# A change to a kernel

A Trainium2 kernel in raw Bass. Each change is traced through the code before it is run; then its result is given, and at the end why.

## The inputs

From the reference program:

~~~python
D_MODEL = 1024
BATCH = 1
SEQ = 512
DEPTH = 2
N_EVEN = (DEPTH + 1) // 2
N_ODD = DEPTH // 2
MLA_HEADS = 8
MLA_Q_RANK = 384
MLA_KV_RANK = 256
MLA_NOPE = 64
MLA_ROPE = 32
MLA_V = 64
MLA_QK = MLA_NOPE + MLA_ROPE
Q_BLOCK = 128
RET_HEADS = 8
RET_DK = 64
RET_DV = 64
RET_CHUNK = 128
RET_DECAY_BASE = 5.0
GLA_HEADS = 4
GLA_DK = 128
GLA_DV = 256
GLA_GATE_RANK = 16
GLA_TAU = 16.0
GLA_CHUNK = 64
D_FF = 2816
CONV_W = 3
ROPE_THETA = 10000.0
EPS = 1e-6
EVEN_SPLIT = (MLA_Q_RANK, MLA_KV_RANK, MLA_ROPE,
              RET_HEADS * RET_DK, RET_HEADS * RET_DK, RET_HEADS * RET_DV, RET_HEADS * RET_DV)
EVEN_IN = MLA_Q_RANK + MLA_KV_RANK + MLA_ROPE + 2 * RET_HEADS * RET_DK + 2 * RET_HEADS * RET_DV
EVEN_OUT = MLA_HEADS * MLA_V + RET_HEADS * RET_DV
ODD_SPLIT = (GLA_HEADS * GLA_DK, GLA_HEADS * GLA_DK, GLA_HEADS * GLA_DV, GLA_HEADS * GLA_DV,
             GLA_GATE_RANK, GLA_GATE_RANK)
ODD_OUT = GLA_HEADS * GLA_DV
D_MIX = D_MODEL
FOX_HEADS = 8
N_GROUPS = 4
def setup_inputs(seed=0):
    out = dict(first_inputs(seed))
    for name, value in second_inputs(seed + 1).items():
        if name != "x":
            out[name + "_2"] = value
    return out
def setup_inputs(seed=0):
    import zlib
    import numpy as np
    out = dict(_drawn_inputs(seed))
    spreads = {}
    factors = {'mla_q_norm': 8.0,
     'mla_kv_norm': 8.0,
     'mla_q_head_norm': 8.0,
     'mla_k_head_norm': 8.0,
     'ret_out_norm': 13.175,
     'gla_b_gate_fwd': 2.996,
     'gla_b_gate_bwd': 3.142,
     'gla_out_norm': 12.255,
     'ffn_conv_b': 2.75,
     's5_a_re_2': 64.0,
     's5_a_im_2': 31.928,
     's5_log_dt_2': 36.304,
     's5_b_re_2': 45.888,
     's5_b_im_2': 49.872,
     's5_c_re_2': 48.296,
     's5_c_im_2': 51.496,
     's5_b_glu_2': 200.0,
     'mlstm_conv_b_2': 48.455,
     'mlstm_i_bias_2': 64.0,
     'moe_b_group_2': 27.109,
     'moe_b_expert_2': 27.149,
     'ffn_norm': 4.205}
    for name, (base, spread) in spreads.items():
        noise = np.random.default_rng([zlib.crc32(name.encode()), seed]).standard_normal(out[name].shape)
        drawn = base * np.exp(spread * noise) if base else spread * noise
        out[name] = jnp.asarray(drawn.astype(out[name].dtype))
    for name, factor in factors.items():
        out[name] = (out[name] * factor).astype(out[name].dtype)
    return out
~~~

## The kernel

This version passes the check below. Parts that the changes do not touch are left out, as marked.

~~~python
from contextlib import ExitStack
import numpy as np
import concourse.bass as bass
from concourse import mybir
ALU = mybir.AluOpType
ACT = mybir.ActivationFunctionType
F32 = mybir.dt.float32
F16 = mybir.dt.float16
U32 = mybir.dt.uint32
I32 = mybir.dt.int32
AX = mybir.AxisListType.X
S = 512
D = 1024
KT = 8
# ... lines 15 to 24 left out
COL = {}
_n = 0
for _name, _w in (
    ("mix_even", 8), ("q_norm", 3), ("kv_norm", 2), ("qhn", 1), ("khn", 1), ("ret_norm", 4),
    ("th_f", 8), ("th_b", 8), ("mix_odd", 8), ("gb_f", 4), ("gb_b", 4), ("gla_norm", 8),
    ("ffn0", 8), ("ffn1", 8), ("cw0", 66), ("cw1", 66), ("cb0", 22), ("cb1", 22),
    ("lng", 32), ("lnb", 32), ("fox_fb", 1), ("a_re", 16), ("a_im", 16), ("log_dt", 16),
    ("s5_d", 4), ("b_glu", 4), ("mcw", 64), ("mcb", 16), ("ib", 1), ("fb", 1),
    ("mb0", 20), ("mb1", 20), ("inv64", 1), ("inv96", 1), ("eps6", 1), ("eps5", 1),
# ... lines 34 to 36 left out
    _n += _w
NCOL = _n
CST = {}
_n = 0
for _name, _w in (
    ("ident", 128), ("nident", 128), ("ones", 128), ("bd64", 128), ("rot64", 128), ("rot96", 128),
    ("maskn", 128), ("maskt", 128), ("mf", 128), ("mb", 128), ("causal", 128),
    ("oh", 64),
):
    CST[_name] = (_n, _w)
    _n += _w
# ... lines 48 to 58 stand in the diff
class Split:
    def __init__(self, hi, lo, ready, inv, t_inv):
        self.hi, self.lo, self.ready, self.inv, self.t_inv = hi, lo, ready, inv, t_inv
class Queues:
    def __init__(self, sem):
        self.make = sem
        self.q = {k: [] for k in ("pe", "act", "dve", "pool", "sp")}
        self.waited = {k: {} for k in self.q}
        self.last = {k: None for k in self.q}
        self.stage = 0
        self.fresh()
    def fresh(self):
        self.sem = {k: self.make(f"s_{k}{self.stage}") for k in ("pe", "act", "dve", "pool")}
        self.count = {k: 0 for k in self.sem}
        self.stage += 1
    def put(self, k, fn, after, sig=True):
        waits = []
        if k in ("act", "dve", "pool"):
            after = [*after, self.last[k]]
# ... lines 78 to 87 left out
        tok = None
        if sig:
            self.count[k] += 1
            tok = (self.sem[k], self.count[k])
            self.last[k] = tok
        self.q[k].append((waits, fn, (tok[0], 1) if sig else None))
        return tok
    def put_waits(self, k, pair, waits):
        for s, v in pair:
            if self.waited[k].get(id(s), 0) < v:
                self.waited[k][id(s)] = v
                waits.append((s, v))
    def dma(self, k, out, in_, sem, value, after=()):
        waits = []
        for t in after:
            if t is not None and self.waited[k].get(id(t[0]), 0) < t[1]:
                self.waited[k][id(t[0])] = t[1]
                waits.append(t)
        self.q[k].append((waits, lambda e: e.dma_start(out, in_), (sem, 16)))
        return (sem, value)
    def gather(self, out, table, rows, sem, value, *after):
        waits = []
        for t in after:
            if t is not None and self.waited["pool"].get(id(t[0]), 0) < t[1]:
                self.waited["pool"][id(t[0])] = t[1]
                waits.append(t)
        at = bass.IndirectOffsetOnAxis(rows, 0)
        self.q["pool"].append((waits, lambda e: e.indirect_dma_start(out, None, table, at), (sem, 16)))
        return (sem, value)
    def wait_all(self, k, after):
        self.q[k].append((list(after), None, None))
# ... lines 119 to 126 left out
    def tt(self, out, a, b, op, *after, eng="dve"):
        return self.put(eng, lambda e: e.tensor_tensor(out, a, b, op), after)
    def ts(self, out, a, s1, s2, op0, op1, *after, eng="dve"):
        if s2 is None:
            return self.put(eng, lambda e: e.tensor_scalar(out, a, s1, None, op0), after)
        return self.put(eng, lambda e: e.tensor_scalar(out, a, s1, s2, op0, op1), after)
    def stt(self, out, a, s, b, op0, op1, *after):
        return self.put("dve", lambda e: e.scalar_tensor_tensor(out, a, s, b, op0, op1), after)
    def scan(self, out, d0, d1, init, op0, op1, *after):
        return self.put("dve", lambda e: e.tensor_tensor_scan(out, d0, d1, init, op0, op1), after)
# ... lines 137 to 142 left out
    def cp(self, out, a, *after, eng="dve"):
        return self.put(eng, lambda e: e.tensor_copy(out, a), after)
    def cpred(self, out, mask, a, *after):
        return self.put("dve", lambda e: e.copy_predicated(out, mask, a), after)
    def memset(self, out, v, *after, eng="pool"):
        return self.put(eng, lambda e: e.memset(out, v), after)
    def act(self, out, a, f, *after, scale=1.0, bias=0.0, total=None):
        if total is not None:
            return self.put("act", lambda e: e.activation(out, a, f, bias=bias, scale=scale, accum_out=total), after)
        return self.put("act", lambda e: e.activation(out, a, f, bias=bias, scale=scale), after)
    def over_partitions(self, out, a, *after):
        return self.put("pool", lambda e: e.partition_all_reduce(out, a, 128, bass.bass_isa.ReduceOp.add), after)
    def mm(self, out, lhsT, rhs, start, stop, *after, sig=False, loose=False):
        return self.put("pe", lambda e: e.matmul(out, lhsT, rhs, start=start, stop=stop,
                                                 skip_group_check=loose), after, sig)
    def tr(self, out, a, ident, *after, sig=False):
        return self.put("pe", lambda e: e.transpose(out, a, ident), after, sig)
    def group(self, out, pairs, *after, start=True, stop=True, loose=False, each=None):
        t = None
        for i, (w, r) in enumerate(pairs):
            last = i == len(pairs) - 1
# ... lines 164 to 168 left out
class Build:
# ... lines 170 to 176 left out
    def col(self, name, i=0, p0=0, p1=128, n=1):
        a = COL[name][0] + i
        return self.cols[p0:p1, a:a + n]
    def cst(self, name, p=128, a=0, n=None):
        c, w = CST[name]
        n = w if n is None else n
        return self.csts[0:p, c + a:c + a + n]
# ... lines 184 to 186 left out
        self.T = self.sb("T", [128, NT, S])
        self.WK = self.T
        self.H = self.T[:, 42:50, :]
        self.AS = self.sb("AS", [128, 2 * KT, S], F16)
# ... lines 191 to 193 left out
        self.cols = self.sb("cols", [128, NCOL])
# ... lines 195 to 197 left out
        self.PB = [self.ctx.enter_context(nc.psum_tensor(f"PB{i}", [128, S], F32)) for i in range(8)]
# ... lines 199 to 207 left out
        self.fr = [()] * 8
# ... lines 209 to 216 left out
        self.raw_tok, self.raw_free, self.pe_done, self.evac, self.inv_tok = {}, {}, {}, {}, {}
        self.part_tok = {}
        self.at = 0
# ... lines 220 to 276 left out
        for _ in range(n):
# ... lines 278 to 285 left out
    def chunk(self, name, t0, t1, kt, act):
# ... lines 287 to 300 left out
    def side(self, name, out, *after):
        self.n_side += 1
        return self.p.dma("pool", out, self.ins[name], self.sem(f"dv{self.n_side}"), 16, after)
    def flat(self, t0, t1, n, p=128):
        return self.T[0:p, t0:t1, :].rearrange("p a b -> p (a b)")[:, 0:n]
    def barrier(self):
        p = self.p
        now = [p.last[k] for k in ("pe", "act", "dve", "pool") if p.last[k] is not None]
        for k in ("pe", "act", "dve", "pool"):
            p.wait_all(k, now)
        p.fresh()
        self.fr = [()] * 8
    def rstd(self, out, bank, n, eps, rows, *after):
        p = self.p
        t = p.act(out, bank, ACT.Ln, *after, scale=1.0 / n, bias=eps)
        return p.act(out, out, ACT.Exp, t, scale=-0.5)
    def norm_stat(self, src, n, bank, tmp, ready):
        p = self.p
        used = [(), ()]
        for i, a in enumerate(src):
            sq = tmp[i % 2]
# ... lines 322 to 326 left out
        self.fr[bank] = (t,)
# ... lines 328 to 348 left out
    def square_sum(self, i, a, *after):
        return self.p.act(self.junk[:, 0:S], a, ACT.Square, *after, total=self.small[:, 256 + i:257 + i])
# ... lines 351 to 356 left out
    def parts(self, tiles, ready=None, log2n=19, measured=None, after=None):
        p = self.p
        t = measured
        if measured is None:
            for i, a in enumerate(tiles):
                t = self.square_sum(i, a, *(ready[i:i + 1] if ready else ()))
        s, inv, t = self.scale_from(len(tiles), log2n, t)
        hi = [self.AS[:, i, :] for i in range(KT)]
        lo = [self.AS[:, KT + i, :] for i in range(KT)]
        got = []
        for i, a in enumerate(tiles):
            b = p.act(hi[i], a, ACT.Identity, t, after, scale=s)
            got.append(p.stt(lo[i], a, s, hi[i], ALU.mult, ALU.subtract, b))
        return Split(hi, lo, got, inv, t)
# ... lines 371 to 381 left out
    def layernorm(self, row):
        p, X, PB = self.p, self.X, self.PB
# ... lines 384 to 387 left out
        self.fr[0] = (mu,)
# ... lines 389 to 396 left out
        self.fr[1] = (t,)
# ... lines 398 to 400 left out
        self.barrier()
    def project(self, name, first, n_tiles, kt, act, banks, use, begin=None):
        p = self.p
        per = min(4, SLOT // (kt * 128))
        n = 0
        for t0 in range(first, first + n_tiles, per):
            t1 = min(t0 + per, first + n_tiles)
            i, wh, wl, sc, t_sc = self.chunk(name, t0, t1, kt, act)
            extra = begin(t0, t1, sc, t_sc) if begin else None
            t_w = self.part_tok[i]
            evac = []
            for t in range(t0, t1):
                b = banks[n % len(banks)]
                n += 1
                for k in range(kt):
                    w = wh[:, t - t0, k, :]
                    p.mm(self.PB[b][:, :], w, act.hi[k], k == 0, False, t_w, act.ready[k], *(self.fr[b] if k == 0 else ()))
                    p.mm(self.PB[b][:, :], w, act.lo[k], False, False)
                    m = p.mm(self.PB[b][:, :], wl[:, t - t0, k, :], act.hi[k], False, k == kt - 1, sig=k == kt - 1)
                self.pe_done[i] = m
                self.advance(9 if t1 - t0 == 1 else 3)
                self.fr[b] = use(t, b, (m, t_sc), sc, extra)
                evac += self.fr[b]
            self.evac[i] = evac
    def project_rows(self, name, first, n_tiles, act, banks, use):
        p = self.p
        n = 0
        for t0 in range(first, first + n_tiles, 4):
            i, wh, wl, sc, t_sc = self.chunk(name, t0, t0 + 4, KT, act)
            t_w = self.part_tok[i]
            evac = []
            for q in range(4):
                b = banks[n % len(banks)]
                n += 1
                out = self.PB[b][:, :].rearrange("p (a c) -> p a c", a=4)
                c = slice(128 * q, 128 * q + 128)
                for k in range(KT):
                    p.mm(out, act.hi[k][:, c], wh[:, :, k, :], k == 0, False, t_w, act.ready[k],
                         *(self.fr[b] if k == 0 else ()))
                    p.mm(out, act.hi[k][:, c], wl[:, :, k, :], False, False)
                    m = p.mm(out, act.lo[k][:, c], wh[:, :, k, :], False, k == KT - 1, sig=k == KT - 1)
                self.advance(3)
                self.fr[b] = use((t0 - first) // 4, q, b, (m, t_sc), sc)
                evac += self.fr[b]
            self.pe_done[i] = m
            self.evac[i] = evac
    def add_out(self, name, act, kt=KT, banks=(4, 5, 6, 7)):
        p, X = self.p, self.X
        def use(t, b, m, sc, extra):
            return (p.stt(X[:, t, :], self.PB[b][:, :], sc, X[:, t, :], ALU.mult, ALU.add, m),)
        self.project(name, 0, 8, kt, act, banks, use)
# ... lines 452 to 455 left out
    def log_sigmoid(self, z, dst, t1, t2, after):
        p = self.p
        a = p.act(t1, z, ACT.Abs, *after)
        a = p.act(t1, t1, ACT.Exp, a, scale=-1.0)
        a = p.act(t1, t1, ACT.Ln, a, bias=1.0)
        b = p.ts(t2, z, 0.0, None, ALU.min, None, *after)
        return p.tt(dst, t2, t1, ALU.subtract, a, b)
# ... lines 463 to 475 left out
    def even0(self):
        p, X, H, WK, PB = self.p, self.X, self.H, self.WK, self.PB
# ... lines 478 to 519 left out
        self.project("w_in_even", 12, 4, KT, act, (0, 1, 2, 3), rope_tile(rq, tmp[6:8]))
        self.project("w_in_even", 16, 4, KT, act, (0, 1, 2, 3), rope_tile(rk, tmp[6:8]))
# ... lines 522 to 524 left out
        wide = self.AS[:, :, :].rearrange("p a b -> p (a b)").bitcast(F32)
# ... lines 526 to 528 left out
        t_w = (p.dma("pool", wide[:, 0:2304], self.ins["w_uq"], self.sem("dmq"), 16, [t_act]),
# ... lines 530 to 539 left out
        self.barrier()
    def retention_tables(self):
        p, sm = self.p, self.small
# ... lines 543 to 552 left out
        flat, flatn = self.flat(34, 36, 896), self.flat(36, 38, 896)
# ... lines 554 to 559 left out
    def retention(self, rq, rk, rv, tables, ready, sq, t_sq, between):
        p, H, PB = self.p, self.H, self.PB
        lg, flat, flatn, t_tab = tables
# ... lines 563 to 567 left out
        sums, outs = {}, {}
# ... lines 569 to 573 left out
        def score(h, j):
            r0 = 64 * (h % 2)
# ... lines 576 to 585 left out
        def value(h, j):
            r0 = 64 * (h % 2)
# ... lines 588 to 598 left out
        def total(i):
            m = p.mm(PB[6][:, :], self.cst("bd64"), sq, True, True, *sums[i], *self.fr[6], sig=True)
            sums[i] = (m,)
            t = p.act(H[:, i, :], PB[6][:, :], ACT.Copy, m)
            self.fr[6] = (t,)
# ... lines 604 to 633 left out
    def mla(self, cq, ckv, kro, c96, s96, wq, wk, wv, t_w, t_kro, t_cq, t_ckv, ret_logs, ret_finish):
        p, H, WK, PB, sm = self.p, self.H, self.WK, self.PB, self.small
# ... lines 636 to 638 left out
        sq = [WK[:, 26, :], WK[:, 27, :]]
# ... lines 640 to 642 left out
        tr, rc = [WK[:, 16, :], WK[:, 17, :]], [WK[:, 18, :], WK[:, 19, :]]
# ... lines 644 to 650 left out
        t_k = t_one
        s_tok = [(), ()]
        n = [0]
        first = [True, True]
        held = []
        def squares(which, src, rows, lhsT, m):
            s = sq[n[0] % 2]
            t = p.act(s[0:rows, :], src, ACT.Square, m, *s_tok[n[0] % 2])
            held.append((which, s[0:rows, :], lhsT, t, n[0] % 2))
            n[0] += 1
            return t
        def add_up(last=False):
# ... lines 663 to 702 left out
        self.fr[4] = self.fr[5] = (t,)
        t_rs = t
        scale = 96.0 ** -0.5
# ... lines 706 to 752 left out
        def divide(h, m):
# ... lines 754 to 756 left out
            t = p.tt(H[o, h // 2, :], PB[b][o, :], rc[h % 2][o, :], ALU.mult, t)
            self.fr[b] = (t,)
            return t
        def nothing(*_):
# ... lines 761 to 769 left out
        for h in range(8):
# ... lines 771 to 781 left out
            if h > 0 and h % 2 == 0:
                self.square_sum(h // 2 - 1, H[:, h // 2 - 1, :], t)
# ... lines 784 to 792 left out
        return self.square_sum(3, H[:, 3, :], t)
    def ffn(self, layer):
        p, WK, PB = self.p, self.WK, self.PB
# ... lines 796 to 799 left out
        done, sums = [], []
        gate = {}
        def begin(t0, t1, sc, t_sc):
            i, w = t0 // 2, tap[(t0 // 4) % 2]
            c = COL[f"cw{layer}"][0]
            src = self.cols[:, c:c + 3 * FF].rearrange("p (j t) -> p j t", j=3)[:, :, i:i + 2]
            return w, p.ts(w, src, sc, None, ALU.mult, None, t_sc, *self.evac.get(self.at - 3, ()))
        def use(t, b, m, sc, extra):
            i = t // 2
            ps = PB[b]
            if t % 2 == 0:
                c = cv[i % 3]
                w = [extra[0][:, j, i % 2:i % 2 + 1] for j in range(3)]
                a = p.act(c, ps[:, :], ACT.Identity, m, extra[1], *(done[i - 3:i - 2] if i >= 3 else ()), scale=w[1],
                          bias=self.col(f"cb{layer}", i))
                a = p.stt(c[:, 1:S], ps[:, 0:S - 1], w[0], c[:, 1:S], ALU.mult, ALU.add, a)
                a = p.stt(c[:, 0:S - 1], ps[:, 1:S], w[2], c[:, 0:S - 1], ALU.mult, ALU.add, a)
                gate[i] = p.act(c, c, ACT.Silu, a)
                return (a,)
            d = p.stt(hid[i], ps[:, :], sc, cv[i % 3], ALU.mult, ALU.mult, m, gate[i])
            done.append(d)
            sums.append(p.act(self.junk[:, 0:S], hid[i], ACT.Square, d, total=self.small[:, 256 + i:257 + i]))
            return (d,)
        self.project(f"w_up{layer}", 0, 2 * FF, KT, act, (0, 1, 2, 3), use, begin)
        self.add_out(f"w_down{layer}", self.parts_in_place(1, FF, 20, sums[-1]), FF)
# ... lines 825 to 831 stand in the diff
        gv = WK[:, 8:16, :].rearrange("p (q a) b -> p q (a b)", q=4)
        gr = [WK[:, i, :] for i in range(16, 24)]
# ... lines 834 to 927 stand in the diff
            for d in range(2):
# ... lines 929 to 978 stand in the diff
        xs = [X[:, i, :] for i in range(KT)]
        fq = [WK[:, i, :] for i in range(0, 4)]
        fk = [WK[:, i, :] for i in range(4, 8)]
        vaug = WK[:, 8:16, :].rearrange("p a b -> p (a b)").rearrange("p (k h e) -> p k h e", k=4, h=8)
        u = [WK[:, i, :] for i in range(16, 20)]
        c = WK[0:8, 20, :]
        t1, t2, one = WK[0:8, 21, :], WK[0:8, 22, :], WK[0:8, 23, :]
        act = self.parts(xs, measured=t_in)
        t_v1 = p.memset(vaug, 1.0)
        t_one = p.memset(one, 1.0)
        wf = self.flat(33, 34, 64).rearrange("p (k e) -> p k e", k=8)
        tw = self.side("w_fox_f", self.flat(33, 34, 64))
# ... lines 991 to 993 left out
        self.project("w_in_even_2", 0, 4, KT, act, (0, 1, 2, 3),
                     lambda i, b, m, s_, x: (p.act(fq[i], PB[b][:, :], ACT.Identity, m, x, scale=qsc),), begin)
        m = p.group(PB[4][0:8, :], [(wf[:, k, :], xs[k]) for k in range(KT)], tw, *self.fr[4])
        t = p.ts(c, PB[4][0:8, :], self.col("fox_fb", 0, 0, 8), None, ALU.add, None, m)
        self.fr[4] = (t,)
        t = self.log_sigmoid(c, c, t1, t2, (t,))
        t_cum = p.scan(t1, one, c, 0.0, ALU.mult, ALU.add, t, t_one)
        cum = t1
        s5, s5_turn = self.s5_setup()
        self.project("w_in_even_2", 4, 4, KT, act, (0, 1, 2, 3),
                     lambda i, b, m, s_, x: (p.act(fk[i - 4], PB[b][:, :], ACT.Identity, m, scale=s_),))
        def use_v(n, k, b, m, s_):
            v = PB[b][:, :].rearrange("p (h e) -> p h e", h=8)
            t = p.act(vaug[:, k, 0:8:2, 0:64], v[:, 0:8:2, :], ACT.Identity, m, t_v1, scale=s_)
            return (p.act(vaug[:, k, 1:8:2, 64:128], v[:, 1:8:2, :], ACT.Identity, m, t_v1, scale=s_),)
        self.project_rows("w_in_even_2", 8, 4, act, (0, 1, 2, 3), use_v)
        s5_turn()
        self.project("w_in_even_2", 12, 4, KT, act, (0, 1, 2, 3),
                     lambda i, b, m, s_, x: (p.act(u[i - 12], PB[b][:, :], ACT.Identity, m, scale=s_),))
        self.barrier()
        self.fox_s5(fq, fk, vaug, cum, u, s5)
        self.barrier()
        ys = [H[:, 4 + i, :] for i in range(4)]
        for i in range(4):
            p.act(ys[i], ys[i], ACT.Gelu_apprx_tanh)
        for i in range(4):
            t = self.square_sum(i, ys[i])
        act = self.parts(ys, log2n=18, measured=t)
        gate = [WK[:, 20 + i, :] for i in range(4)]
        self.grow()
        def use(i, b, m, s_, extra):
            a = p.act(gate[i], PB[b][:, :], ACT.Sigmoid, m, scale=s_, bias=self.col("b_glu", i))
            t = p.tt(ys[i], ys[i], gate[i], ALU.mult, a, act.ready[3])
            self.square_sum(i, H[:, i, :])
            self.square_sum(4 + i, ys[i], t)
            return (a,)
        self.project("w_glu", 0, 4, 4, act, (0, 1, 2, 3), use)
        t = p.last["act"]
        weights = self.moe_weights(0)
        self.add_out("w_out_even_2", self.parts([H[:, i, :] for i in range(KT)], measured=t, after=self.pe_done[self.at - 1]))
        self.barrier()
        self.layernorm(0)
        return weights
    def s5_setup(self):
        p, WK, PB, sm = self.p, self.WK, self.PB, self.small
        br, bi = (self.flat(38 + i, 39 + i, 512).rearrange("p (s c) -> p s c", s=16) for i in range(2))
        tbr = self.side("s5_br", self.flat(38, 39, 512))
        tbi = self.side("s5_bi", self.flat(39, 40, 512))
        (dt, mag, th, k, r, cs, sn, nre, nim, den, zr, zi, f, t1) = (
            sm[:, 16 * i:16 * i + 16] for i in range(14))
        are, aim = self.col("a_re", n=16), self.col("a_im", n=16)
        M, A, SB = ALU.mult, ALU.add, ALU.subtract
        t = p.act(dt, self.col("log_dt", n=16), ACT.Exp)
        t = p.tt(mag, are, dt, M, t)
        t_mag = p.act(mag, mag, ACT.Exp, t)
# ... lines 1049 to 1051 left out
        t = p.stt(r, k, -C1, th, M, A)
        t = p.stt(r, k, -C2, r, M, A)
        t = p.stt(r, k, -C3, r, M, A)
        t = p.ts(r, r, PI_IN, -PI_IN, ALU.min, ALU.max)
        p.ts(f, r, 1.0 / TWO_PI, None, M, None)
        a = p.act(cs, r, ACT.Abs, t)
        a = p.act(cs, cs, ACT.Sin, a, scale=-1.0, bias=self.col("halfpi"))
# ... lines 1059 to 1074 left out
        v3 = lambda a: a.rearrange("p (s c) -> p s c", s=16)
        bbr, bbi, tx = (WK[:, i, :] for i in (40, 41, 24))
        bbrT, bbiT, T = (WK[:, i, :] for i in (35, 36, 37))
# ... lines 1078 to 1086 left out
        p.cp(T, ti, t, eng="pool")
        def turn():
            for b, src, dst, t in ((5, bbr, bbrT, t_r), (6, bbi, bbiT, t_i)):
                for q in range(4):
                    cc = slice(128 * q, 128 * q + 128)
# ... lines 1092 to 1094 left out
    def fox_s5(self, fq, fk, vaug, cum, u, system):
        p, H, WK, PB, sm = self.p, self.H, self.WK, self.PB, self.small
        M, A, SB = ALU.mult, ALU.add, ALU.subtract
        wide = self.AS[:, :, :].rearrange("p a b -> p (a b)").bitcast(F32).rearrange("p (t s) -> p t s", t=8)
# ... lines 1099 to 1118 left out
        def make(h):
            r0 = 64 * (h % 2)
            j = h % 2
            m = p.mm(PB[CB][:, :], fsel[:, 128 * h:128 * h + 128], cum, True, False, t_fs, *self.fr[CB], sig=True,
                     loose=True)
# ... lines 1124 to 1128 left out
        def score(h, i):
            b = bank()
            n = 128 * i + 128
            p.mm(PB[b][:, 0:n], qT[h % 2][0:97, 128 * i:n], kT[h % 2][0:97, 0:n], True, False, *ready[h], *self.fr[b],
                 loose=True)
# ... lines 1134 to 1142 left out
        def prob(h, i):
            b = bank()
            lo = 128 * i
            p.mm(PB[b][:, lo:S], kT[h % 2][0:97, lo:lo + 128], qT[h % 2][0:97, lo:S], True, False, *ready[h], *self.fr[b],
                 loose=True)
# ... lines 1148 to 1163 left out
        bbrT, bbiT, T, mag, f = system
# ... lines 1165 to 1216 left out
        def add(st):
# ... lines 1218 to 1286 left out
    def moe(self, layer, weights=None):
        p, X, T, PB, sm = self.p, self.X, self.T, self.PB, self.small
        NE, NB = 16, 23
# ... lines 1290 to 1306 left out
        tw = self.side(f"w_route{layer}", T[:, 47, 0:160])
# ... lines 1308 to 1343 left out
        num, tok = ni[:, 0:NE], ni[:, 32:36]
# ... lines 1345 to 1351 left out
        self.fr[7] = (t,)
        def wide(a, n=4):
# ... lines 1354 to 1374 left out
        gv, goh = top(gp)
# ... lines 1376 to 1386 left out
        one = [tile(4, 4, 4, wide=True) for _ in range(2)]
        both = tile(4, 16, wide=True)
# ... lines 1389 to 1394 left out
        flat = both.rearrange("p q e -> p (q e)")
# ... lines 1396 to 1408 left out
        more, end, far, one16 = (tile(16, wide=True) for _ in range(4))
# ... lines 1410 to 1419 left out
        at, over = tile(4, 16, wide=True), tile(4, 16, wide=True)
# ... lines 1421 to 1424 left out
        self.fr[6] = (t,)
        p.tt(at, at, over, A)
        pos, rel = tile(2, 4, wide=True), tile(8, wide=True)
        for a, ps in zip(pairs, (pos[:, 0, :], pos[:, 1, :])):
# ... lines 1429 to 1545 left out
        row = 2 * layer + 1
        lastm = p.last["pe"]
        first, sums = {}, []
# ... lines 1549 to 1584 left out
        self.barrier()
        return Split(hi, lo, got, inv, self.t_gain) if row < 3 else None
    def odd1(self, act):
        p, X, H, WK, PB, sm = self.p, self.X, self.H, self.WK, self.PB, self.small
# ... lines 1589 to 1593 left out
        wg = self.flat(41, 42, 512).rearrange("p (k e) -> p k e", k=8)
        tw = self.side("w_mgate", self.flat(41, 42, 512))
# ... lines 1596 to 1601 left out
        def conv(i, b, m, sc, extra):
            ps, c = PB[b], qk[i]
# ... lines 1604 to 1618 left out
        one = WK[0:8, 40, :]
# ... lines 1620 to 1622 left out
        self.fr[4] = (t, t_i)
# ... lines 1624 to 1634 left out
        self.barrier()
# ... lines 1636 to 1644 left out
        for h in range(8):
            mb = 6 + h % 2
# ... lines 1647 to 1672 left out
        for h in range(8):
            mb = 6 + h % 2
# ... lines 1675 to 1678 left out
        self.barrier()
        weights = self.moe_weights(1)
        self.add_out("w_out_odd_2", self.parts([H[:, i, :] for i in range(KT)], [None] * KT))
        self.barrier()
# ... lines 1683 to 1685 left out
    def finish(self):
# ... lines 1687 to 1691 left out
        with self.nc.Block() as block:
            @block.sync
            def _(e):
                p.run("sp", e)
            @block.tensor
            def _(e):
                p.run("pe", e)
            @block.scalar
            def _(e):
                p.run("act", e)
            @block.vector
            def _(e):
                p.run("dve", e)
            @block.gpsimd
            def _(e):
# ... lines 1707 to 1727 left out
def tiles_of(w, order=None):
    k, n = w.shape
    nt = -(-n // 128)
    out = np.zeros((k, nt * 128), w.dtype)
    out[:, :n] = w
    out = out.reshape(k // 128, 128, nt, 128).transpose(2, 1, 0, 3)
    return np.ascontiguousarray(out if order is None else out[order])
def pair_up(a, b):
    ta, tb = tiles_of(a), tiles_of(b)
# ... lines 1737 to 1740 left out
def constants():
    c = np.zeros((128, NCST), np.float32)
    def at(name):
# ... lines 1744 to 1757 left out
    at("maskn")[:] = np.where(i[None] > i[:, None], np.float32(-1e30), 0)
    at("maskt")[:] = np.where(i[:, None] > i[None], np.float32(-1e30), 0)
    same = i[:, None] // 64 == i[None] // 64
    at("mf")[:] = same & (i[:, None] <= i[None])
    at("mb")[:] = same & (i[:, None] > i[None])
    at("causal")[:] = i[:, None] <= i[None]
    for h in range(8):
        at("oh")[:, 8 * h + h] = 1
# ... lines 1766 to 1774 left out
def layout(**a):
# ... lines 1776 to 1778 left out
    out["xT"] = np.ascontiguousarray(a["x"][0].T)
# ... lines 1780 to 1782 left out
    cols = np.zeros((128, NCOL), f32)
    def put(name, v, i=0):
# ... lines 1785 to 1789 left out
        cols[:, c:c + n] = full.reshape(n, 128).T
# ... lines 1791 to 1796 left out
    for name, v, n in (("th_f", a["ret_theta_fwd"][0], 8), ("th_b", a["ret_theta_bwd"][0], 8)):
        cols[:, COL[name][0]:COL[name][0] + n] = v[None]
    put("mix_odd", a["mix_norm_odd"])
    put("gb_f", a["gla_b_gate_fwd"])
    put("gb_b", a["gla_b_gate_bwd"])
    put("gla_norm", a["gla_out_norm"])
    for l in range(2):
# ... lines 1804 to 1806 left out
        c = COL[f"mb{l}"][0]
        cols[:, c:c + 4] = a["moe_b_group_2"][l][None]
        cols[:, c + 4:c + 20] = a["moe_b_expert_2"][l].reshape(1, 16)
# ... lines 1810 to 1820 left out
    cols[32:40, COL["fb"][0]] = a["mlstm_f_bias_2"][0]
    inv32 = (f32(10000.0) ** (-np.arange(32, dtype=f32) / f32(32))).astype(f32)
    inv16 = (f32(10000.0) ** (-np.arange(16, dtype=f32) / f32(16))).astype(f32)
    cols[:, COL["inv64"][0]] = np.tile(inv32, 4)
    cols[64:96, COL["inv96"][0]] = np.tile(inv16, 2)
    cols[:, COL["eps6"][0]] = 1e-6
    cols[:, COL["eps5"][0]] = 1e-5
    cols[:, COL["halfpi"][0]] = np.pi / 2
    cols[:, COL["one"][0]] = 1
    out["cols"] = cols
    w = a["w_in_even"][0]
    cut = np.cumsum([0, 384, 256, 32, 512, 512, 512, 512])
    cq, ckv, kro, rq, rk, rv, rg = (w[:, cut[i]:cut[i + 1]] for i in range(7))
    out["w_in_even"] = np.concatenate([tiles_of(x) for x in (cq, kro, rv, rg, rq, rk, ckv)])
    out["w_uq"] = np.ascontiguousarray(a["mla_w_uq"][0].reshape(3, 128, 8, 96).transpose(1, 2, 0, 3)).reshape(128, -1)
# ... lines 1836 to 1842 stand in the diff
    out["w_gate"] = g.reshape(32, -1)
    out["w_out_odd"] = tiles_of(a["w_out_odd"][0])
    for l in range(2):
        up = a["ffn_w_up"][l]
        out[f"w_up{l}"] = pair_up(up[:, :2816], up[:, 2816:])
        out[f"w_down{l}"] = tiles_of(a["ffn_w_down"][l])
        wr = np.concatenate([a["moe_w_group_2"][l], a["moe_w_expert_2"][l].transpose(1, 0, 2).reshape(D, 16)], 1)
        out[f"w_route{l}"] = rows_of(wr).reshape(128, -1)
        up = np.concatenate([a["moe_w_gate_2"][l], a["moe_w_up_2"][l]], 2).reshape(16, 8, 128, 512)
        out[f"moe_up{l}"] = np.ascontiguousarray(up.transpose(0, 2, 1, 3)).reshape(16 * 128, 4096)
# ... lines 1853 to 1855 left out
    out["w_in_even_2"] = tiles_of(np.concatenate([w[:, 0:1536], w[:, 1544:2056]], 1))
# ... lines 1857 to 1867 left out
    out["w_glu"] = tiles_of(a["s5_w_glu_2"][0])
    out["w_out_even_2"] = tiles_of(a["even_w_out_2"][0])
    w = a["odd_w_in_2"][0]
    out["w_in_odd_2"] = tiles_of(w[:, :4096])
# ... lines 1872 to 1875 left out
    out["w_out_odd_2"] = tiles_of(a["odd_w_out_2"][0])
    return out
def kernel(**inputs):
# ... lines 1879 to 1887 left out
    return np.ascontiguousarray(r.results[0]["outT"].T)[None]
~~~

## The check

Each version is built for the chip and then run in the instruction-level simulator with its race detector on. The run must end, and the outputs must be finite and agree with the reference within bounds. A version can fail by a data race, a semaphore race, a deadlock, NaN or inf, wrong values, a read of memory that it has not written, or a refusal by the build. The simulator fills memory that was never written with NaN and refuses most reads of bytes that still belong to an earlier tile.

## Change 1, to the kernel above

~~~diff
--- before.py
+++ after.py
@@ -48,11 +48,11 @@
 NCST = _n
 WEIGHTS = (
     ("w_in_even", 22, 8), ("w_out_even", 8, 8), ("w_up0", 44, 8), ("w_down0", 8, 22),
-    ("w_in_odd", 25, 8), ("w_out_odd", 8, 8), ("w_up1", 44, 8), ("w_down1", 8, 22),
+    ("w_odd_qk", 8, 8), ("w_odd_a", 1, 8), ("w_odd_v", 16, 8), ("w_out_odd", 8, 8), ("w_up1", 44, 8), ("w_down1", 8, 22),
     ("w_in_even_2", 16, 8), ("w_glu", 4, 4), ("w_out_even_2", 8, 8), ("w_in_odd_2", 32, 8), ("w_out_odd_2", 8, 8),
 )
 PHASE_OF = {
-    "even0": ("w_in_even", "w_out_even"), "ffn0": ("w_up0", "w_down0"), "odd0": ("w_in_odd", "w_out_odd"),
+    "even0": ("w_in_even", "w_out_even"), "ffn0": ("w_up0", "w_down0"), "odd0": ("w_odd_qk", "w_odd_a", "w_odd_v", "w_out_odd"),
     "ffn1": ("w_up1", "w_down1"), "even1": ("w_in_even_2", "w_glu", "w_out_even_2"),
     "moe0": (), "odd1": ("w_in_odd_2", "w_out_odd_2"), "moe1": (),
 }
@@ -825,7 +825,6 @@
         self.barrier()
     def odd0(self):
         p, X, H, WK, PB, sm = self.p, self.X, self.H, self.WK, self.PB, self.small
-        hs = [H[:, i, :] for i in range(KT)]
         act = self.normed("mix_odd", 2, [WK[:, 36 + i, :] for i in range(3)])
         gq = [WK[:, i, :] for i in range(0, 4)]
         gk = [WK[:, i, :] for i in range(4, 8)]
@@ -834,94 +833,155 @@
         ga = WK[:, 24, :]
         sc = 128.0 ** -0.5
         qsc = [self.sc[:, 42:43]]
+        T = [WK[:, i, :] for i in range(25, 40)]
+        wide = self.AS[:, :, :].rearrange("p a b -> p (a b)").bitcast(F32).rearrange("p (t s) -> p t s", t=8)
+        wg = self.flat(40, 42, 1024, 32)
+        tw = self.side("w_gate", wg)
+        wg = wg.rearrange("p (d n) -> p d n", d=2)
         def begin(t0, t1, sc_, t_sc):
             return p.ts(qsc[0], sc_, sc, None, ALU.mult, None, t_sc)
-        self.project("w_in_odd", 0, 4, KT, act, (0, 1, 2, 3),
+        self.project("w_odd_qk", 0, 4, KT, act, (0, 1, 2, 3),
                      lambda i, b, m, s_, x: (p.act(gq[i], PB[b][:, :], ACT.Identity, m, x, scale=qsc[0]),), begin)
-        self.project("w_in_odd", 4, 4, KT, act, (0, 1, 2, 3),
+        self.project("w_odd_qk", 4, 4, KT, act, (0, 1, 2, 3),
                      lambda i, b, m, s_, x: (p.act(gk[i - 4], PB[b][:, :], ACT.Identity, m, scale=s_),))
-        self.project_rows("w_in_odd", 8, 8, act, (0, 1, 2, 3),
+        self.project("w_odd_a", 0, 1, KT, act, (0,),
+                     lambda i, b, m, s_, x: (p.act(ga, PB[b][:, :], ACT.Identity, m, scale=s_),))
+        t_ga = p.last["act"]
+        self.project_rows("w_odd_v", 0, 8, act, (0, 1, 2, 3),
                           lambda n, q, b, m, s_: (p.act(gv[:, q, 512 * n:512 * n + 512], PB[b][:, :], ACT.Identity, m,
                                                         scale=s_),))
-        self.project("w_in_odd", 16, 8, KT, act, (0, 1, 2, 3),
-                     lambda i, b, m, s_, x: (p.act(gr[i - 16], PB[b][:, :], ACT.Silu, m, scale=s_),))
-        self.project("w_in_odd", 24, 1, KT, act, (0,),
-                     lambda i, b, m, s_, x: (p.act(ga, PB[b][:, :], ACT.Identity, m, scale=s_),))
-        self.barrier()
-        wide = self.AS[:, :, :].rearrange("p a b -> p (a b)").bitcast(F32)[0:32, 0:1024]
-        tw = self.side("w_gate", wide)
-        wg = wide.rearrange("p (d n) -> p d n", d=2)
-        T = [WK[:, i, :] for i in range(25, 42)]
-        at = T[0:2]
-        chunk = T[2:4]
+        t_gv = p.last["act"]
+        ax, bb, qc = T[0:2], T[2:4], T[4:6]
+        at = [T[6:8], [wide[:, i, :] for i in (0, 1)]]
+        qb = [T[8:10], [wide[:, i, :] for i in (2, 3)]]
+        kc = [T[10:12], [wide[:, i, :] for i in (4, 5)]]
+        chunk, rr = T[12:14], T[14]
+        sst = [[wide[:, 6 + d, 256 * i:256 * i + 256] for i in range(2)] for d in range(2)]
+        dec = [[sm[:, 16 * e + 8 * d:16 * e + 8 * d + 8] for d in range(2)] for e in range(2)]
+        mask = [self.cst("mf").bitcast(U32), self.cst("mb").bitcast(U32)]
+        v3 = lambda a: a.rearrange("p (c t) -> p c t", t=64)
         for d in range(2):
-            p.memset(at[d], 0.0)
+            p.memset(at[0][d], 0.0)
             t = p.memset(chunk[d], 1.0)
             edge = 0 if d == 0 else 63
             t_c = p.memset(chunk[d][:, edge:S:64], 0.0, t)
-        ax, bb = T[4], T[5]
-        qc, kc, kd, qb = T[6], T[7], T[8], T[9:11]
-        kdn = T[11:13]
-        sst = [[T[13 + d][:, 256 * i:256 * i + 256] for i in range(2)] for d in range(2)]
-        sq, rr = T[15], T[16]
-        dec = [sm[:, 8 * d:8 * d + 8] for d in range(2)]
-        mask = [self.cst("mf").bitcast(U32), self.cst("mb").bitcast(U32)]
-        v3 = lambda a: a.rearrange("p (c t) -> p c t", t=64)
-        tail = ()
-        at_read = [(), ()]
-        kdn_read = [(), ()]
-        qb_read = [(), ()]
-        s_read = [(), ()]
-        kc_read = ()
-        kd_read = ()
-        for h in range(4):
-            heads = []
-            for d in range(2):
-                m = p.mm(PB[0][:, :], wg[:, d, 128 * h:128 * h + 128], ga[0:32, :], True, True, tw, *self.fr[0],
+        none = [(), ()]
+        bb_read, qc_read = list(none), list(none)
+        at_read, qb_read, kdn_read = ([list(none), list(none)] for _ in range(3))
+        done = {}
+        ZB, AB, TB, NB, SB_ = 4, 0, 1, 1, (2, 5)
+        obank = lambda h: (3, 4) if h % 2 == 0 else (6, 7)
+        def gates(h, zb, ab, tb):
+            e = h % 2
+            tok = [{}, {}]
+            D2 = range(2)
+            for d in D2:
+                k = tok[d]
+                m = p.mm(PB[zb][:, :], wg[:, d, 128 * h:128 * h + 128], ga[0:32, :], True, True, tw, t_ga, *self.fr[zb],
                          sig=True)
-                bias = self.col("gb_f" if d == 0 else "gb_b", h)
-                z = p.ts(bb, PB[0][:, :], bias, None, ALU.add, None, m)
-                self.fr[0] = (z,)
-                t = self.log_sigmoid(bb, bb, ax, qc, (z, *kc_read))
+                z = p.ts(bb[d], PB[zb][:, :], self.col("gb_f" if d == 0 else "gb_b", h), None, ALU.add, None, m, *bb_read[d])
+                self.fr[zb] = (z,)
+                k["min"] = p.ts(qc[d], bb[d], 0.0, None, ALU.min, None, *qc_read[d])
+                p.act(ax[d], bb[d], ACT.Abs, z)
+                p.act(ax[d], ax[d], ACT.Exp, scale=-1.0)
+            yield
+            for d in D2:
+                tok[d]["ln"] = p.act(ax[d], ax[d], ACT.Ln, bias=1.0)
+            yield
+            for d in D2:
+                k = tok[d]
+                p.tt(bb[d], qc[d], ax[d], ALU.subtract, k["ln"])
                 if d == 0:
-                    t = p.scan(ax, chunk[0], bb, 0.0, ALU.mult, ALU.add, t, t_c)
+                    k["b"] = p.scan(ax[d], chunk[0], bb[d], 0.0, ALU.mult, ALU.add, t_c)
                 else:
-                    t = p.scan(ax[:, ::-1], chunk[1][:, ::-1], bb[:, ::-1], 0.0, ALU.mult, ALU.add, t, t_c)
-                b3 = v3(ax)
-                mid, last = (32, 63) if d == 0 else (31, 0)
-                t_b = t
-                t = p.tt(v3(bb), b3, b3[:, :, mid:mid + 1].to_broadcast([128, 8, 64]), ALU.subtract, t_b)
-                a = p.act(qc, bb, ACT.Exp, t, scale=1.0 / 16)
-                a2 = p.act(kc, bb, ACT.Exp, t, scale=-1.0 / 16, *())
-                t_q = p.tt(qc, qc, gq[h], ALU.mult, a)
-                t_k = p.tt(kc, kc, gk[h], ALU.mult, a2)
-                a = p.act(qb[d], ax, ACT.Exp, t_b, *qb_read[d], scale=1.0 / 16)
-                t_qb = p.tt(qb[d], qb[d], gq[h], ALU.mult, a)
-                t = p.tt(v3(bb), b3[:, :, last:last + 1].to_broadcast([128, 8, 64]), b3, ALU.subtract, a2)
-                a = p.act(kd, bb, ACT.Exp, t, *kd_read, scale=1.0 / 16)
-                t_kd = p.tt(kd, kd, gk[h], ALU.mult, a)
-                t_dec = p.act(dec[d], b3[:, :, last:last + 1].rearrange("p c o -> p (c o)"), ACT.Exp, t_b, *s_read[d],
-                              scale=1.0 / 16)
+                    k["b"] = p.scan(ax[d][:, ::-1], chunk[1][:, ::-1], bb[d][:, ::-1], 0.0, ALU.mult, ALU.add, t_c)
+                mid = 32 if d == 0 else 31
+                b3 = v3(ax[d])
+                k["mid"] = p.tt(v3(bb[d]), b3, b3[:, :, mid:mid + 1].to_broadcast([128, 8, 64]), ALU.subtract)
+            yield
+            for d in D2:
+                k = tok[d]
+                b3 = v3(ax[d])
+                last = 63 if d == 0 else 0
+                k["q"] = p.act(qc[d], bb[d], ACT.Exp, k["mid"], scale=1.0 / 16)
+                k["k"] = p.act(kc[e][d], bb[d], ACT.Exp, *kdn_read[e][d], scale=-1.0 / 16)
+                k["qb"] = p.act(qb[e][d], ax[d], ACT.Exp, *qb_read[e][d], scale=1.0 / 16)
+                k["dec"] = p.act(dec[e][d], b3[:, :, last:last + 1].rearrange("p c o -> p (c o)"), ACT.Exp, scale=1.0 / 16)
+            yield
+            for d in D2:
+                k = tok[d]
+                b3 = v3(ax[d])
+                last = 63 if d == 0 else 0
+                k["far"] = p.tt(v3(bb[d]), b3[:, :, last:last + 1].to_broadcast([128, 8, 64]), b3, ALU.subtract, k["k"])
+                k["q"] = p.tt(qc[d], qc[d], gq[h], ALU.mult, k["q"])
+                k["k"] = p.tt(kc[e][d], kc[e][d], gk[h], ALU.mult)
+                k["kd"] = p.act(bb[d], bb[d], ACT.Exp, k["far"], scale=1.0 / 16)
+            yield
+            for d in D2:
+                k = tok[d]
+                k["kd"] = p.tt(bb[d], bb[d], gk[h], ALU.mult, k["kd"])
+                k["qb"] = p.tt(qb[e][d], qb[e][d], gq[h], ALU.mult, k["qb"])
                 for q in range(4):
                     c = slice(128 * q, 128 * q + 128)
-                    m = p.mm(PB[1][:, c], kc[:, c], qc[:, c], True, True, t_q, t_k, *(self.fr[1] if q == 0 else ()),
-                             sig=q == 3)
-                kc_read = (m,)
-                t_at = p.cpred(at[d].rearrange("p (q j) -> p q j", q=4),
-                               mask[d].unsqueeze(1).to_broadcast([128, 4, 128]),
-                               PB[1][:, :].rearrange("p (q j) -> p q j", q=4), m, *at_read[d])
-                self.fr[1] = (t_at,)
+                    m = p.mm(PB[ab][:, c], kc[e][d][:, c], qc[d][:, c], True, True, k["q"], k["k"],
+                             *(self.fr[ab] if q == 0 else ()), sig=q == 3)
+                qc_read[d] = (m,)
+                k["at"] = p.cpred(at[e][d].rearrange("p (q j) -> p q j", q=4),
+                                  mask[d].unsqueeze(1).to_broadcast([128, 4, 128]),
+                                  PB[ab][:, :].rearrange("p (q j) -> p q j", q=4), m, t_c, *at_read[e][d])
+                self.fr[ab] = (k["at"],)
+            yield
+            for d in D2:
+                k = tok[d]
                 for q in range(4):
                     c = slice(128 * q, 128 * q + 128)
-                    m = p.tr(PB[2][:, c], kd[:, c], self.cst("ident"), t_kd, *(self.fr[2] if q == 0 else ()),
+                    m = p.tr(PB[tb][:, c], bb[d][:, c], self.cst("ident"), k["kd"], *(self.fr[tb] if q == 0 else ()),
                              sig=q == 3)
-                kd_read = (m,)
-                t_kn = p.act(kdn[d], PB[2][:, :], ACT.Copy, m, *kdn_read[d])
-                self.fr[2] = (t_kn,)
-                heads.append((t_qb, t_dec, t_at, t_kn))
+                bb_read[d] = (m,)
+                k["kdn"] = p.act(kc[e][d], PB[tb][:, :], ACT.Copy, m)
+                self.fr[tb] = (k["kdn"],)
+            done[h] = tok
+            yield
+        g = gates(0, ZB, 5, 6)
+        t_ones = t_c
+        def use_r(i, b, m, s_, x):
+            t = p.act(gr[i - 8], PB[b][:, :], ACT.Silu, m, scale=s_)
+            next(g, None)
+            return (t,)
+        self.project("w_odd_v", 8, 8, KT, act, (0, 1, 2, 3), use_r)
+        m_act = self.pe_done[self.at - 1]
+        next(g, None)
+        for d in range(2):
+            t_c = p.memset(at[1][d], 0.0, m_act)
+        finals = {}
+        def squares(h):
+            for e, b in enumerate(obank(h)):
+                finals[h, e] = p.act(H[:, 2 * h + e, :], PB[b][:, :], ACT.Square, finals[h])
+        def total(h):
+            for e in range(2):
+                m = p.mm(PB[NB][:, :], self.cst("ones"), H[:, 2 * h + e, :], e == 0, e == 1, finals[h, e],
+                         *(self.fr[NB] if e == 0 else ()), sig=True)
+            finals[h] = m
+        def scaled(h):
+            t = self.rstd(rr, PB[NB][:, :], 256, self.col("eps6"), 128, finals[h])
+            self.fr[NB] = (t,)
+            for e, b in enumerate(obank(h)):
+                i = 2 * h + e
+                x = p.stt(H[:, i, :], PB[b][:, :], self.col("gla_norm", i), rr, ALU.mult, ALU.mult, t)
+                self.fr[b] = (x,)
+                finals[h, e] = p.tt(H[:, i, :], H[:, i, :], gr[i], ALU.mult)
+        def head_sum(h):
+            for e in range(2):
+                t = self.square_sum(2 * h + e, H[:, 2 * h + e, :], finals[h, e])
+            return t
+        for h in range(4):
+            e_ = h % 2
+            tok = done[h]
+            banks = obank(h)
             first = [True, True]
             def out(e, cols, w, r, *after, sig=False):
-                m = p.mm(PB[3 + e][:, cols], w, r, first[e], False, *after, *(self.fr[3 + e] if first[e] else ()),
+                b = banks[e]
+                m = p.mm(PB[b][:, cols], w, r, first[e], False, *after, *(self.fr[b] if first[e] else ()),
                          sig=sig, loose=True)
                 first[e] = False
                 return m
@@ -929,50 +989,52 @@
                 for q in range(4):
                     for e in range(2):
                         c = slice(128 * q, 128 * q + 128)
-                        m = out(e, c, gv[:, q, 256 * h + 128 * e:256 * h + 128 * e + 128], at[d][:, c], heads[d][2],
-                                sig=True)
-                at_read[d] = (m,)
+                        m = out(e, c, gv[:, q, 256 * h + 128 * e:256 * h + 128 * e + 128], at[e_][d][:, c], tok[d]["at"],
+                                t_gv, sig=True)
+                at_read[e_][d] = (m,)
             t_s = [None, None]
             m_in = [None, None]
+            g = gates(h + 1, AB, AB, TB) if h < 3 else iter(())
+            fr_s = [self.fr[b] for b in SB_]
             for n in range(8):
                 for d in range(2):
-                    t_qb, t_dec, t_at, t_kn = heads[d]
+                    k = tok[d]
                     c = n if d == 0 else 7 - n
                     cc = slice(64 * c, 64 * c + 64)
                     prev, new = sst[d][(n + 1) % 2], sst[d][n % 2]
-                    if n > 0:
-                        for e in range(2):
-                            m_in[d] = out(e, cc, prev[:, 128 * e:128 * e + 128], qb[d][:, cc], t_s[d], t_qb, sig=True)
+                    ps = PB[SB_[d]][:, 0:256]
                     if n < 7:
                         r0 = 64 * (c % 2)
                         q = c // 2
-                        b = 5 + d
-                        m = p.mm(PB[b][:, 0:256], kdn[d][r0:r0 + 64, 128 * q:128 * q + 128],
-                                 gv[r0:r0 + 64, q, 256 * h:256 * h + 256], True, True, t_kn, *self.fr[b], sig=True)
-                        kdn_read[d] = (m,)
+                        m = p.mm(ps, kc[e_][d][r0:r0 + 64, 128 * q:128 * q + 128],
+                                 gv[r0:r0 + 64, q, 256 * h:256 * h + 256], True, True, k["kdn"], *fr_s[d], sig=True, loose=True)
+                        kdn_read[e_][d] = (m,)
+                    if n > 0:
+                        for e in range(2):
+                            m_in[d] = out(e, cc, prev[:, 128 * e:128 * e + 128], qb[e_][d][:, cc], t_s[d], k["qb"], sig=True)
+                    if n < 7:
                         if n == 0:
-                            t_s[d] = p.cp(new, PB[b][:, 0:256], m, *qb_read[d])
+                            t_s[d] = p.cp(new, ps, m, *qb_read[1 - e_][d], m_act)
                         else:
-                            t_s[d] = p.stt(new, prev, dec[d][:, c:c + 1], PB[b][:, 0:256], ALU.mult, ALU.add, m, t_dec,
-                                           t_s[d])
-                            s_read[d] = (t_s[d],)
-                        self.fr[b] = (t_s[d],)
-            qb_read = [(m_in[0],), (m_in[1],)]
-            last = m_in[1]
-            for e in range(2):
-                t = p.act(sq, PB[3 + e][:, :], ACT.Square, last, *tail)
-                m2 = p.mm(PB[7][:, :], self.cst("ones"), sq, e == 0, e == 1, t, *(self.fr[7] if e == 0 else ()),
-                          sig=True)
-                tail = (m2,)
-            t = self.rstd(rr, PB[7][:, :], 256, self.col("eps6"), 128, m2)
-            self.fr[7] = (t,)
-            for e in range(2):
-                i = 2 * h + e
-                x = p.stt(H[:, i, :], PB[3 + e][:, :], self.col("gla_norm", i), rr, ALU.mult, ALU.mult, t)
-                self.fr[3 + e] = (x,)
-                p.tt(H[:, i, :], H[:, i, :], gr[i], ALU.mult, x)
-        self.barrier()
-        self.add_out("w_out_odd", self.parts(hs, [None] * KT))
+                            t_s[d] = p.stt(new, prev, dec[e_][d][:, c:c + 1], ps, ALU.mult, ALU.add, m, k["dec"], *was[d])
+                        fr_s[d] = (t_s[d],)
+                was = [(m_in[0],), (m_in[1],)]
+                next(g, None)
+                if h > 0 and n == 1:
+                    total(h - 1)
+                if h > 0 and n == 2:
+                    scaled(h - 1)
+                if h > 0 and n == 5:
+                    head_sum(h - 1)
+            for d in range(2):
+                self.fr[SB_[d]] = fr_s[d]
+            qb_read[e_] = [(m_in[0],), (m_in[1],)]
+            finals[h] = m_in[1]
+            squares(h)
+        total(3)
+        scaled(3)
+        t = head_sum(3)
+        self.add_out("w_out_odd", self.parts([H[:, i, :] for i in range(KT)], measured=t, after=finals[3]))
         self.barrier()
     def even1(self, t_in=None):
         p, X, H, WK, PB, sm = self.p, self.X, self.H, self.WK, self.PB, self.small
@@ -1836,7 +1898,8 @@
     kv = a["mla_w_ukv"][0].reshape(2, 128, 8, 2, 64).transpose(1, 3, 0, 2, 4)
     out["w_ukv"] = np.ascontiguousarray(kv).reshape(128, -1)
     out["w_out_even"] = tiles_of(a["w_out_even"][0])
-    out["w_in_odd"] = tiles_of(a["w_in_odd"][0])
+    w = a["w_in_odd"][0]
+    out["w_odd_qk"], out["w_odd_v"], out["w_odd_a"] = (tiles_of(x) for x in (w[:, :1024], w[:, 1024:3072], w[:, 3072:]))
     g = np.zeros((32, 2, 512), f32)
     g[0:16, 0] = a["gla_w_gate_fwd"][0]
     g[16:32, 1] = a["gla_w_gate_bwd"][0]
~~~

### Trace

1. Hunks in order.
- Tables: `w_in_odd` (25 tiles) becomes `w_odd_qk` 8, `w_odd_a` 1, `w_odd_v` 16.
- `odd0` head: `hs` goes. T is now WK 25..39, `wide` is a float32 view of AS, and `w_gate` loads into slots 40..41.
- Projections run in the order qk, a, v rows, r. The barrier after them goes.
- `gates` is a seven-yield generator over ax, bb, qc, kc, at, qb, dec and three banks.
- Recurrence: banks 2 and 5, outputs (3,4) or (6,7), NB = 1. `total`, `scaled` and `head_sum` are deferred. The barrier before `add_out` goes, replaced by `measured=t, after=finals[3]`.
- Host: `w_in_odd` is cut at 1024 and 3072.

2. Tile counts. The columns are 512+512+1024+1024+32 = 3104. The cuts give 1024/128 = 8, 2048/128 = 16, and 32 padded to 128 = 1. `project_rows("w_odd_v", 0, 8…)` takes t0 = 0, 4, and `project("w_odd_v", 8, 8…)` takes 8..15, so `gr[i - 8]` runs 0..7. The order used matches `PHASE_OF`. Whether the two extra names move a scale column onto `self.sc[:, 42:43]` depends on lines left out; no printed line shows an overlap.

3. Space. AS is 16*512 fp16 = 16384 bytes per partition, or 8*512 fp32, so `wide` has exactly 8 tiles: at 0..1, qb 2..3, kc 4..5, sst 6..7. Slots 40..41 lie below H at 42, and `flat(40, 42, 1024, 32)` is exactly two slots. No allocation is added.

4. Does anything write AS while the projections read it? `gates(0)` has e = 0 and writes nothing in AS. `at[1]` memsets wait `m_act`, the last matmul of the r projection. The first sst write, `p.cp(new, ps, m, *qb_read[1 - e_][d], m_act)`, waits too. `gates(1)` writes kc[1] and qb[1] on ACT after `k["mid"]`, a DVE token later than that cp; the final Silu on ACT had also waited for the last matmul. Ordered.

5. Pool memsets without the old barrier. `chunk = T[12:14]` is WK 37, 38, and `normed` received WK 36..38 as scratch. `t = p.memset(chunk[d], 1.0)` names no token. Can it land while `normed` reads scratch? The Pool queue reaches it after whatever Pool work the preceding five weight chunks put there. If weight splitting runs partly on Pool and waits for `pe_done`, it is ordered; those lines, and `normed` itself, are left out. This stays an open risk, not a shown fault. `at[0]` (31, 32) is outside the named scratch and follows the ffn barrier.

6. Generator count. Eight `use_r` calls advance `g` eight times. The seventh ends with `done[0] = tok`, the eighth finishes it, and `next(g, None)` is harmless. Inside a head, n = 0..7 likewise gives eight advances, so `done[h + 1]` exists before the next head. `t_c` is a closure name: gates(0) sees the chunk memset, later ones the later `at[1]` memset on the same in-order-chained engine. Both suffice.

7. Inside `gates`, do the unlisted waits matter? `put` adds `self.last[k]` for ACT, DVE and Pool, so same-engine order carries a completion token.
- bb: z waits `bb_read` (the transposes); `k["far"]` overwrites bb after `k["k"]`, the later of the two Exps that read it.
- qc: min waits `qc_read`; the Exp waits `k["mid"]`, after the subtract that reads qc.
- ax: Abs waits z, which follows the previous head's far on DVE.
- kc multiply has no token, but far just before it waited for that Exp.
- kdn overwrites kc after the transposes, which follow the score matmuls on PE; matmuls complete in program order by the Trainium skill's TensorE page.
- dec[e]: written after `k["mid"]`, behind all the stt of the head two back.

8. Double buffers. gates(h+1) during head h uses e = (h+1)%2, last used by head h-1. `qb_read[e_]`, `at_read` and `kdn_read` were set there, and each is named by the new writer. For h = 0, e = 1 the lists are empty, closed by step 4.

9. State tiles. At n = 0 the cp writes sst[d][0]. Its previous reader is head h-1 at n = 7, and `qb_read[1 - e_]` holds that m_in. At n = 1 `was` holds None tokens and sst[d][1] is written; its last reader, n = 6 of the head before, precedes the m_in already waited for. At n = 2 the stt writes sst[d][0], read at n = 1; `was` is that m_in. At n = 6 it is n = 5's. At n = 7 nothing is written. `was` is assigned before its first use at n = 1.

10. Banks. gates(0) uses 4, 5, 6 beside projection banks 0..3. Head 0 takes 3, 4 with their `fr`, and `fr_s` starts from fr[2] and fr[5]. The state matmul at n waits `fr_s[d]`, the DVE token of n-1. Head 1 takes 6 (fr = kdn) and 7. Head 2 takes 3, 4 after `scaled(0)` at h = 1, n = 2 released them; head 3 takes 6, 7 after `scaled(1)`. Bank 0 serves z then scores, each through fr[0]. Bank 1 serves `total` at n = 1, rstd at n = 2, transposes at n = 6: fr[1] is the Exp after the Ln, then the kdn copy. No two engines meet unordered.

11. Accumulation bits. `out` starts once per bank, then adds with `first[e]` False. By the skill's PSUM page the start clears the whole bank's bits, so other columns overwrite first and then add. State products moved to other banks, so their start flag cannot clear an output group.

12. Tail of a head. Squares on ACT wait `finals[h]` = m_in[1], the last output matmul of both banks and directions. They write H, `total` reads it, rstd waits it, and stt overwrites H after t. Is rr rewritten under a DVE reader? The square for h waited for m_in at n = 7, which waited for a t_s issued after scaled(h-1). For h = 3 the same chain holds. `head_sum` names the DVE product, and gr was written earlier on ACT.

13. `parts` at the end writes AS on ACT after `finals[3]`, the last PE reader of `wide`; DVE sst readers precede the products that head_sum waited for. All eight columns 256..263 are filled: six by n = 5 of heads 1..3, two after. Banks 4..7 in `add_out` have released tokens. `measured` and `after` are existing arguments.

14. Legality. Pool touches only SBUF. DVE binary ops have at most one PSUM input. Every wait names an already emitted token, so queue order admits no cycle.

15. Weighing. No printed line leads to a fault. The riskiest shown access is the reuse of AS, closed by `m_act` in the cp and memsets. The residual risk is the tokenless chunk memset over `normed` scratch, a possible data race, then the fixed scale column. The forecast is a pass.

Verdict before the run: it passes the check (chance of passing: 74 in 100).

### Result

The version passed the check.

## Why change 1 passed

A near version failed with a data race:

~~~text
PsumBankConflict: PSUM bank conflict (core 0): PE WRITE(PB5) and the earlier PE WRITE(PB5) both use PSUM bank 5, partitions 0-31, and nothing orders them: the earlier instruction is PE instruction #3269 and engine PE is only synchronized with PE instructions through #3252. PSUM collision: two Tensor Engine matmuls from different row tiles (stationary operands at SBUF partitions 0 and 64, tiling mode 64x128) write the same PSUM bank quadrant (partitions 0-127 and 0-127) without ordering. The PE array runs different row tiles of one tiling mode concurrently; on trn2 this is NRT error 1004 (PSUM_COLLISION) at 4 or more fp32 columns per matmul and silently wrong sums at 1-2 columns.
[cut]
~~~

From that version to this one:

~~~diff
--- before.py
+++ after.py
@@ -870,5 +870,5 @@
         at_read, qb_read, kdn_read = ([list(none), list(none)] for _ in range(3))
         done = {}
-        ZB, AB, TB, NB, SB_ = 4, 0, 1, 2, 5
+        ZB, AB, TB, NB, SB_ = 4, 0, 1, 1, (2, 5)
         obank = lambda h: (3, 4) if h % 2 == 0 else (6, 7)
         def gates(h, zb, ab, tb):
@@ -996,5 +996,5 @@
             m_in = [None, None]
             g = gates(h + 1, AB, AB, TB) if h < 3 else iter(())
-            fr_s = [self.fr[SB_], self.fr[SB_]]
+            fr_s = [self.fr[b] for b in SB_]
             for n in range(8):
                 for d in range(2):
@@ -1003,5 +1003,5 @@
                     cc = slice(64 * c, 64 * c + 64)
                     prev, new = sst[d][(n + 1) % 2], sst[d][n % 2]
-                    ps = PB[SB_][:, 256 * d:256 * d + 256]
+                    ps = PB[SB_[d]][:, 0:256]
                     if n < 7:
                         r0 = 64 * (c % 2)
@@ -1027,5 +1027,6 @@
                 if h > 0 and n == 5:
                     head_sum(h - 1)
-            self.fr[SB_] = (fr_s[0][0], fr_s[1][0])
+            for d in range(2):
+                self.fr[SB_[d]] = fr_s[d]
             qb_read[e_] = [(m_in[0],), (m_in[1],)]
             finals[h] = m_in[1]
~~~

The easiest place to break is the pair of state matmuls in each trip `n`. Direction 0 has `c = n`, direction 1 has `c = 7 - n`, so the parities always differ and `r0 = 64 * (c % 2)` puts one stationary operand at partition 0 and the other at 64: two row tiles of 64 rows.

The near version sent both to `PB[SB_]` with `SB_ = 5`, in separate column halves. Besides `k["kdn"]`, each waited only for its own direction's `fr_s[d]`. The message shows two PE writes of PB5 from partitions 0 and 64, with PE synchronized only through #3252 while the earlier write is #3269. They are likely the state matmuls of the two directions.

The rule is in the message and in the Trainium skill's PSUM page: different row tiles may not write one bank at the same time, and disjoint columns do not help.

Here `ps = PB[SB_[d]][:, 0:256]` with `(2, 5)` gives each direction its own bank. Within one bank the row tile still alternates from trip to trip. `*fr_s[d]` closes that: it holds the DVE token `t_s[d]`, which waited for the previous matmul `m`. Moving `NB` from 2 to 1 frees bank 2, and `self.fr[SB_[d]] = fr_s[d]` carries each bank's token to the next head.

The trace in hindsight. One clause of step 13 is false: `total(3)` has reassigned `finals[3]` to its own matmul, which reads `cst("ones")` and H, not `wide`. The order still holds, because that matmul follows the last PE reader of `wide` on PE and matmuls complete in program order. Step 10 decided the result: it gives banks 2 and 5 and closes each with "the DVE token of n-1", which also separates the alternating row tiles inside one bank. Its reasons stop short of the real risk, though. "No two engines meet unordered" does not cover two PE writes from different row tiles, and no step works out `r0` or asks why the directions need separate banks. Step 11 treats the banks only as a matter of accumulation bits.

Step 5 rested on left-out lines for the chunk memset, and step 2 left the scale column open. The pass settles both for this checker; neither was run on a chip.

To carry over. When a change places matmuls of one tiling mode with stationary operands at partitions 0 and 64 near each other, and their outputs share a partition quadrant, check that they write different PSUM banks, or that the second comes behind an explicit drain or waits for a token that follows the first's completion; separate columns of one bank and PE queue order are not enough.
